# A change to a kernel

A Trainium2 kernel in Tile. Each change is traced through the code before it is run; then its result is given, and at the end why.

## The inputs

From the reference program:

~~~python
D_MODEL = 1024
BATCH = 1
SEQ = 512
DEPTH = 2
HEAD_DIM = 64
BLOCK = 128
A_Q_HEADS = 8
A_KV_HEADS = 2
A_WINDOW = 128
B_Q_HEADS = 8
B_KV_HEADS = 2
CMP_LEN = 32
CMP_STRIDE = 16
CMP_HIDDEN = 128
SLC_LEN = 64
N_SLC = 16
N_LOCAL_SLC = 2
B_WINDOW = 512
D_FF = 2816
CONV_WIDTH = 3
ROPE_THETA = 10000.0
EPS = 1e-6
TINY = 1e-30
A_WIDTH = A_Q_HEADS * HEAD_DIM
A_KV_WIDTH = A_KV_HEADS * HEAD_DIM
B_WIDTH = B_Q_HEADS * HEAD_DIM
B_KV_WIDTH = B_KV_HEADS * HEAD_DIM
N_NSA_GATES = 3 * B_Q_HEADS
IN_SIZES = (A_WIDTH, A_KV_WIDTH, A_KV_WIDTH,
            B_WIDTH, B_KV_WIDTH, B_KV_WIDTH, B_KV_WIDTH, B_KV_WIDTH, B_KV_WIDTH, B_KV_WIDTH,
            N_NSA_GATES, D_MODEL, D_MODEL)
IN_COLS = sum(IN_SIZES)
SSM_HEAD_DIM = 64
SSM_HEADS = D_MODEL // SSM_HEAD_DIM
SSM_WIDTH = SSM_HEADS * SSM_HEAD_DIM
SSM_GROUPS = 2
SSM_STATE = 128
SSM_CONV = 7
SSM_CHUNK = 128
ATTN_HEAD_DIM = 64
ATTN_HEADS = D_MODEL // ATTN_HEAD_DIM
ATTN_KV_HEADS = ATTN_HEADS // 4
WINDOW = 128
def setup_inputs(seed=0):
    out = dict(first_inputs(seed))
    for name, value in second_inputs(seed + 1).items():
        if name != "x":
            out[name + "_2"] = value
    return out
def setup_inputs(seed=0):
    import zlib
    import numpy as np
    out = dict(_drawn_inputs(seed))
    spreads = {}
    factors = {'cmp_b1': 3.645,
     'ffn_conv_b': 4.15,
     'conv_b_2': 8.0,
     'd_skip_2': 2.67,
     'attn_sink_2': 8.0,
     'ffn_conv_b_2': 8.0,
     'rel_bias_2': 2.743}
    for name, (base, spread) in spreads.items():
        noise = np.random.default_rng([zlib.crc32(name.encode()), seed]).standard_normal(out[name].shape)
        drawn = base * np.exp(spread * noise) if base else spread * noise
        out[name] = __import__('jax').numpy.asarray(drawn.astype(out[name].dtype))
    for name, factor in factors.items():
        out[name] = (out[name] * factor).astype(out[name].dtype)
    return out
~~~

## The kernel

This version passes the check below. Parts that the changes do not touch are left out, as marked.

~~~python
import math
from contextlib import ExitStack
import numpy as np
import concourse.bass as bass
import concourse.tile as tile
from concourse import mybir
from concourse._compat import with_exitstack
F32 = mybir.dt.float32
F32R = mybir.dt.float32r
I32 = mybir.dt.int32
AF = mybir.ActivationFunctionType
OP = mybir.AluOpType
AX = mybir.AxisListType
T = 512
D = 1024
KT = 8
FT = 22
CH = 8
# ... lines 19 to 23 left out
NWU, NKW = 13, 9
# ... lines 25 to 32 left out
def _plan():
# ... lines 34 to 63 left out
    for l in range(2):
# ... lines 65 to 74 left out
        for m in range(KT):
            proj("w_in", l, ga + 128 * m)
        for m in range(KT):
            for k in range(4):
                plan.append(("w_branch_a", l, k * 128, [(128 * m, 128)]))
        for m in range(KT):
            proj("w_in", l, gb + 128 * m)
        parts("w_branch_b", l, 0, 4, 3, range(NB))
        for m in range(NB, KT):
            parts("w_branch_b", l, 0, 4, 3, [m])
        for m in range(KT):
            proj("w_out", l, 128 * m)
        ffn("ffn_w_up", "ffn_w_down", l)
    for l in range(2):
# ... lines 89 to 103 left out
        parts("w_out_2", l, 0, KT, 4, range(NO))
        for m in range(NO, KT):
            parts("w_out_2", l, 0, KT, 4, [m])
        for m in range(KT):
            parts("w_out_2", l, KT, KT, 4, [m])
        ffn("w_up_2", "w_down_2", l)
    return plan
PLAN = _plan()
NTILES = len(PLAN)
assert NTILES % CH == 0
# ... lines 114 to 120 stand in the diff
        c, i = divmod(t, CH)
        o = 0
        for c0, n in cols:
            out[c, :, i, o:o + n] = arrs[name][l, r:r + 128, c0:c0 + n]
            o += n
    return out.reshape(NCHUNK, 128, CH * 128)
_CS = {}
def _consts():
    parts = []
    pos = 0
    def add(name, a):
        nonlocal pos
        a = np.asarray(a, np.float32)
        _CS[name] = (pos, a.shape[1])
        parts.append(a)
        pos += a.shape[1]
    p = np.arange(128)
    r, c = p[:, None], p[None, :]
    add("ident", np.eye(128))
# ... lines 140 to 198 left out
def trunk_kernel(ctx: ExitStack, tc: tile.TileContext, xT, positions, wts, cst_d, oh_d, rb_d, cw1_d,
# ... lines 200 to 203 left out
    V, A, G, PE = nc.vector, nc.scalar, nc.gpsimd, nc.tensor
    cpool = ctx.enter_context(tc.tile_pool(name="cpool", bufs=1))
    ppool = ctx.enter_context(tc.tile_pool(name="ppool", bufs=2))
    wpool = ctx.enter_context(tc.tile_pool(name="wpool", bufs=4))
# ... lines 208 to 210 left out
    def big(name, dt=F32):
        return pools["t"].tile([128, T], dt, tag="t", name=name)
    def small(n, name, bufs=2):
        return pools["s"].tile([128, n], F32, tag=name, name=name, bufs=bufs)
    banks, held = list(range(8)), {}
    def bank(name, hold=False):
        b = banks.pop(0)
        t = psum.tile([128, T], F32, tag=f"b{b}", name=name)
        if hold:
            held[id(t)] = (b, t)
        else:
            banks.append(b)
        return t
    def free(t):
        banks.append(held.pop(id(t))[0])
    busy = {"act": False}
    class Stream:
        LOAD, CONV = 7, 3
        def __init__(self):
            self.t = 0
            self.loaded = 0
            self.conved = 0
            self.raw = {}
# ... lines 234 to 239 stand in the diff
                r = wpool.tile([128, CH * 128], F32, tag="raw", name="wraw", bufs=4)
                nc.sync.dma_start(r, wts[c])
                self.raw[c] = r
                self.loaded += 1
        def conv(self, upto, later=False):
            while self.conved < min(upto, NCHUNK):
                c = self.conved
                r = self.raw.pop(c)
                h = wpool.tile([128, CH * 128], F32R, tag="wh", name="wh", bufs=4)
                lo = wpool.tile([128, CH * 128], F32R, tag="wl", name="wl", bufs=4)
                if BYV[c]:
                    self.subs.append((lo, r, h))
                else:
                    A.activation(lo, r, AF.Copy, scale=-1.0)
                    G.dma_start(out=lo, in_=wts[c], accum_op=OP.add)
                if busy["act"] and not BYV[c]:
                    G.tensor_copy(h, r)
                else:
                    A.activation(h, r, AF.Copy)
                self.hl[c] = (h, lo)
                self.conved += 1
            while len(self.subs) > (1 if later and BYV[self.conved - 1] else 0):
                lo, r, h = self.subs.pop(0)
                V.tensor_sub(lo, r, h.bitcast(F32))
        def defer(self, n, fn):
            self.later.append((self.t + n, fn))
        def due(self, t):
            while True:
                e = min(self.later, key=lambda e: e[0], default=None)
                if e is None or e[0] > t:
                    return
                self.later.remove(e)
                e[1]()
        def flush(self):
            self.due(NTILES + 1000)
# ... lines 275 to 290 stand in the diff
                    self.defer(1, f)
            self.defer(1, f)
    W = Stream()
    W.load(1)
    resid = {"d": xT}
    def load_x(x=None, m=None):
        x = [] if x is None else x
        for i in range(KT) if m is None else (m,):
            t = big("x")
            nc.sync.dma_start(t, resid["d"][:, i, :])
            x.append(t)
        return x
    def store_x(x, name):
        d = dpool.tile([128, KT, T], F32, name=name)
        for m in range(KT):
            nc.sync.dma_start(d[:, m, :], x[m])
        resid["d"] = d
    prm = {}
    def load_params(kind, l):
        n, src = (NP1, prm1_d) if kind == 1 else (NP2, prm2_d)
        t = ppool.tile([128, max(NP1, NP2)], F32, tag="prm", name="prm")
        nc.sync.dma_start(t[:, :n], src[l])
        prm[kind, l] = t
    load_params(1, 0)
# ... lines 315 to 318 left out
    ident = C("ident")
    ones = cpool.tile([128, 128], F32, name="ones")
    V.memset(ones, 1.0)
    epst = cpool.tile([128, 1], F32, name="epst")
    V.memset(epst, EPS)
    def split(h, lo, src, eng_l=None, scale=None):
        if scale is None:
            A.activation(h, src, AF.Copy)
            (eng_l or V).tensor_sub(lo, src, h.bitcast(F32))
        else:
            A.activation(h, src, AF.Identity, bias=0.0, scale=scale)
            V.scalar_tensor_tensor(lo, src, scale, h.bitcast(F32), op0=OP.mult, op1=OP.subtract)
    class Squares:
        def __init__(self, n=KT, late=False):
            self.n, self.late = n, late
            self.i = 0
            self.p = []
            self.stat = None
        def add(self, src, scale=1.0):
            q = big("sq")
            A.activation(q, src, AF.Square, scale=scale)
            if self.i < 2 or (self.late and self.i == self.n - 1):
                self.p.append(q)
            else:
                e = self.i % 2
                V.tensor_add(self.p[e], self.p[e], q)
            self.i += 1
            if self.i == self.n - (1 if self.late else 0):
                V.tensor_add(self.p[0], self.p[0], self.p.pop(1))
        def sums(self, upto):
            if self.stat is None:
                self.stat = bank("stat", True)
                self.done = 0
            for a in range(self.done, upto):
                for j in range(4):
                    PE.matmul(self.stat[:, 128 * a + j:128 * a + j + 1], self.p[a][:, 128 * j:128 * j + 128],
                              ones[:, 0:1], start=True, stop=True)
            self.done = upto
    def rstd_a(sq, n, act=False):
        sq.sums(len(sq.p))
        ps = sq.stat
        v = small(4, "var")
        V.tensor_reduce(v, ps[:, 0:128 * len(sq.p)].rearrange("p (a j) -> p j a", j=128)[:, 0:4, :], AX.X, OP.add)
        free(ps)
        r4 = small(4, "rs")
        if act:
            A.activation(v, v, AF.Sqrt, bias=epst, scale=1.0 / n)
            V.reciprocal(r4, v)
            return r4
        t4 = small(4, "rt")
        V.tensor_scalar(v, v, 1.0 / n, EPS, op0=OP.mult, op1=OP.add)
        V.tensor_scalar(r4.bitcast(I32), v.bitcast(I32), -0.5, float(0x5F3759DF), op0=OP.mult, op1=OP.add)
        for _ in range(3):
            V.tensor_mul(t4, r4, r4)
            V.scalar_tensor_tensor(t4, t4, -0.5, v, op0=OP.mult, op1=OP.mult)
            V.scalar_tensor_tensor(r4, t4, 1.5, r4, op0=OP.add, op1=OP.mult)
        return r4
    def warm_sqrt():
        A.activation(small(1, "warm"), epst, AF.Sqrt)
    def keep_warm(n):
        t = bank("warm")
        for _ in range(n):
            PE.matmul(t[:, 0:128], ones, ones, start=True, stop=True)
    def spread(r4):
        pb = bank("statb", True)
        for j in range(4):
            PE.transpose(pb[:, 128 * j:128 * j + 128], r4[:, j:j + 1].to_broadcast([128, 128]), ident)
        return pb
    def rstd_b(r4, name="R"):
        R = big(name)
        pb = spread(r4)
        V.tensor_copy(R, pb)
        free(pb)
# ... lines 392 to 400 stand in the diff
    def dense(keys, hs, evac):
        acc = bank("acc", True)
        n = len(hs)
        for k in range(n):
            mm3(acc, W.next(keys(k)), hs[k], k == 0, k == n - 1)
            if k < n - 1:
                yield
        late = evac(acc)
        free(acc)
        if late:
            late()
        yield
    def dense_parts(keys, hs, cut, evacs):
        accs = [bank("acc", True) for _ in evacs]
        n = len(hs)
        for a, b in ((0, cut), (cut, n)):
            for acc, evac in zip(accs, evacs):
                for k in range(a, b):
                    mm3(acc, W.next(keys(k)), hs[k], k == 0, k == n - 1)
                    if k == n - 1:
                        evac(acc)
                        free(acc)
# ... lines 423 to 438 stand in the diff
            for f in late:
                if f:
                    f()
            if after:
                after()
        W.defer(5, finish)
    def run(gen):
        for _ in gen:
            pass
    def run_some(gen, n):
# ... lines 449 to 455 stand in the diff
            hs.append((h, lo))
        return hs, sq, f
    def chain(*gens):
        for g in gens:
            yield from g
    LAG, NEAR = (0, 6, 9), (0, 4, 7)
    class Fill:
        def __init__(self, gen):
            self.gen = gen
        def step(self, n):
            for _ in range(n):
                if self.gen is None:
                    return
                try:
                    next(self.gen)
                except StopIteration:
                    self.gen = None
        def finish(self):
            if self.gen is not None:
                run(self.gen)
                self.gen = None
    def run_units(units, lags, fill, per, tail=0, prep=()):
        n = len(units)
        pend = {}
        prep = sorted(prep, key=lambda e: e[0])
        step = 0
        acc = 0.0
        while step < n + lags[-1] or pend:
            for _ in range(2):
                if prep and prep[0][0] <= step:
                    prep.pop(0)[1]()
            for k in reversed(range(len(lags))):
                u = step - lags[k]
                if 0 <= u < n:
                    for d, f in units[u][k]() or []:
                        pend.setdefault(step + d, []).append(f)
# ... lines 492 to 505 left out
        X[h] = t = big("X", F32R)
# ... lines 507 to 526 left out
    def head_units(h, score, ranges, order, vt, o, final):
# ... lines 528 to 530 left out
        def unit(j):
# ... lines 532 to 553 left out
            def Vv():
# ... lines 555 to 561 left out
                ps = hd.pop("ps")
# ... lines 563 to 577 left out
    def spread_pair(o):
        wide = o.pop("f")
        pb = bank("dsp", True)
# ... lines 581 to 583 left out
    def factor_pair(o):
        pb = o.pop("b")
# ... lines 586 to 594 left out
    def key(name, l, col=None):
        return lambda k: (name, l, 128 * k)
    rope = {}
    def rope_tables():
        posi = big("posi", I32)
        nc.sync.dma_start(posi, positions)
        yield
# ... lines 602 to 604 left out
        yield
        parts2pi = []
        rest = 2 * math.pi
        for bits in (8, 8, 8):
            e = math.frexp(rest)[1]
            c = math.floor(rest * 2.0 ** (bits - e)) / 2.0 ** (bits - e)
            parts2pi.append(c)
            rest -= c
        parts2pi.append(float(np.float32(rest)))
        MAGIC = 12582912.0
        k = big("kq")
        for sc in (4096.0, 1.0):
            V.tensor_scalar(k, ang, 1.0 / (2 * math.pi * sc), MAGIC, op0=OP.mult, op1=OP.add)
            V.tensor_scalar(k, k, -MAGIC, None, op0=OP.add)
            yield
            for c in parts2pi:
                V.scalar_tensor_tensor(ang, k, -c * sc, ang, op0=OP.mult, op1=OP.add)
                yield
        V.tensor_scalar(ang, ang, math.pi, -math.pi, op0=OP.min, op1=OP.max)
        yield
# ... lines 625 to 627 left out
        yield
        yield
        cs, sn = cpool.tile([128, T], F32, name="cosT"), cpool.tile([128, T], F32, name="sinT")
        A.activation(cs, neg, AF.Sin)
        A.activation(sn, ang, AF.Sin, scale=C("sign"))
        rope["cos"], rope["sin"] = cs, sn
    def layer1(l, x, hs, sq, gnext, side):
        P = prm[1, l]
        def pc(name):
            o, n = P1[name]
            return P[:, o:o + n]
        if l:
            store_x(x, f"xa{l}")
        win = key("w_in", l)
        cw1 = {}
        def load_cw1(kv):
            for q in range(4):
                t = big("cw1")
                nc.sync.dma_start(t.rearrange("p (i c) -> p i c", i=4), cw1_d[l, :, kv, 4 * q:4 * q + 4, :])
                cw1[kv, q] = t
        load_cw1(0)
        st = {}
        rt = rope_tables() if l == 0 else iter(())
        next(rt, None)
        def evac_r(name):
            def f(acc):
                t = big(name)
                V.tensor_mul(t, acc, st["R"])
                st[name] = t
            return f
        def proj(name):
            run(dense(win, hs, evac_r(name)))
        def swap(src):
            sw = big("swap")
            for b in range(4):
                o = b ^ 1
                nc.sync.dma_start(sw[32 * b:32 * b + 32, :], src[32 * o:32 * o + 32, :])
            return sw
        def rotate(src, sw, name):
            r = big(name)
            V.tensor_mul(r, src, rope["cos"])
            G.tensor_mul(sw, sw, rope["sin"])
            V.tensor_add(r, r, sw)
            return r
        def tokens(src, name):
            pt = bank("tok")
            for j in range(4):
                PE.transpose(pt[:, 128 * j:128 * j + 128], src[:, 128 * j:128 * j + 128], ident)
            return [value_parts(pt, s, name) for s in range(2)]
        cmp = {}
        def windows(src):
            out = []
            for g in range(2):
                t2 = big("t2")
                nc.sync.dma_start(t2[0:64, :], src[64 * g:64 * g + 64, :])
                nc.sync.dma_start(t2[64:128, 0:T - 1], src[64 * g:64 * g + 64, 1:T])
# ... lines 684 to 697 left out
        def hidden(kv, gt):
            ps = bank("hid")
# ... lines 700 to 744 left out
        def cmp_scores(i):
            ps = bank("sc")
# ... lines 747 to 780 left out
        X = {}
# ... lines 782 to 794 left out
        dense_group(win, hs, [evac_r(nm) for nm in ("kcb", "vcb", "ka", "qa0")], sq, st, x, after)
# ... lines 796 to 837 left out
        def gates():
# ... lines 839 to 843 left out
            g3 = gt.rearrange("p (i n) -> p i n", i=4)
# ... lines 845 to 849 left out
            def f(acc):
                t = big("gx")
                V.tensor_mul(t, acc, st["R"])
                A.activation(t, t, AF.Tanh, scale=0.5)
                store[m] = t
            return f
        def mixa_evac(m):
            def f(acc):
                t = ta.pop(m)
                V.scalar_tensor_tensor(t, t, 1.0, acc, op0=OP.add, op1=OP.mult)
                mx[m] = t
# ... lines 861 to 865 left out
        def split_pair(ot, dst):
            h, lo = big("oh", F32R), big("ol", F32R)
# ... lines 868 to 870 left out
        def halves(name):
            if half:
                return half.pop()
            t = big(name)
            half.append(t[:, 256:512])
            return t[:, 0:256]
        def score_of(h, X, K, mask, k0, init, nm, den, last):
            def f(i):
                b0 = k0(i)
                w = 128 * (i + 1 - b0)
                col = 2 * i + h % 2
                sp = bank("sp")
                scores(sp, w, X[h], K[h // 4], i, 128 * b0)
                if last and i == 3:
                    del X[h]
                p = big("p") if mask.shape[1] > 256 else halves("p")
                V.tensor_tensor_reduce(p[:, 0:w], sp[:, 0:w], mask[:, mask.shape[1] - w:], -0.125, init, OP.add, OP.min,
                                       nm[:, col:col + 1])
                A.activation(p[:, 0:w], p[:, 0:w], AF.Exp, bias=nm[:, col:col + 1], scale=-1.0,
                             accum_out=den[:, col:col + 1])
                return p, b0
# ... lines 892 to 897 left out
        for a in range(4):
            nm, den = small(8, "nm", bufs=8), small(8, "den", bufs=8)
            o = {}
            def fin(a=a, o=o, nm=nm, den=den):
# ... lines 902 to 906 left out
                def scale():
# ... lines 908 to 931 left out
        for a in range(4):
            acc = {}
            for br, (kk, vv) in enumerate((("s", vs), ("w", vw))):
# ... lines 935 to 946 left out
                def join(a, acc):
                    g = a // 2
                    pc_ = bank("oc")
                    for i in range(4):
                        PE.matmul(pc_[:, 128 * i:128 * i + 128],
# ... lines 952 to 956 left out
                    G.tensor_add(t, t, acc[1].pop("t"))
                for e in range(2):
                    h = 2 * a + e
                    units += head_units(
                        h, score_of(h, X, kS[kk], C("maskC"), lambda i: 0, BIG, nm, den, br == 1),
# ... lines 962 to 967 left out
        ms = []
        def mixb_evac(m):
            def f(acc):
                t = tb.pop(m)
                V.scalar_tensor_tensor(t, t, 1.0, acc, op0=OP.add, op1=OP.mult)
                V.tensor_add(t, t, mx.pop(m))
                h, lo = big("mh", F32R), big("ml", F32R)
                split(h, lo, t)
                ms.append((h, lo))
            return f
        hs.clear()
        busy["act"] = False
        run(dense_parts(key("w_branch_b", l), obT, 3, [mixb_evac(m) for m in range(NB)]))
# ... lines 981 to 1003 stand in the diff
        cw, cb = pc("cw"), pc("cb")
        def conv(idx, name):
            def f(acc):
                u = big("u")
                V.tensor_mul(u, acc, st3["R"])
                def late():
                    c = big("c")
                    A.activation(c, u, AF.Identity, bias=cb[:, idx:idx + 1], scale=cw[:, 88 + idx:89 + idx])
                    V.scalar_tensor_tensor(c[:, 1:T], u[:, 0:T - 1], cw[:, 44 + idx:45 + idx], c[:, 1:T],
                                           op0=OP.mult, op1=OP.add)
                    V.scalar_tensor_tensor(c[:, 2:T], u[:, 0:T - 2], cw[:, idx:idx + 1], c[:, 2:T], op0=OP.mult,
                                           op1=OP.add)
                    st3[name] = c
                return late
            return f
        def pair(i):
            if l == 0 and i > 2:
                side.step(1)
            if i == 0:
                dense_group(key("ffn_w_up", l), hs, [conv(0, "a0"), conv(FT, "v0"), conv(1, "a1"),
                                                     conv(FT + 1, "v1")],
                            sq3, st3, x)
                x.clear()
            elif i > 1:
                run(dense(key("ffn_w_up", l), hs, conv(i, f"a{i}")))
                run(dense(key("ffn_w_up", l), hs, conv(FT + i, f"v{i}")))
            later(i, gated)
        def gated(i):
            a, v = st3.pop(f"a{i}"), st3.pop(f"v{i}")
# ... lines 1033 to 1040 stand in the diff
            def ev(acc):
                if hf == 0:
                    y = big("y")
                    A.activation(y, acc, AF.Copy)
                    ys.append(y)
                else:
                    y = ys[ev.m]
                    V.tensor_add(y, y, acc)
                    sq4.add(y)
                    ev.m += 1
            ev.m = 0
# ... lines 1052 to 1069 stand in the diff
    def product(acts, i, a, v):
        V.tensor_mul(a, a, v)
        yield
        h, lo = big("ah", F32R), big("al", F32R)
        A.activation(h, a, AF.Copy)
        yield
        V.tensor_sub(lo, a, h.bitcast(F32))
        acts[i] = (h, lo)
    def later(i, gated):
        for j in () if i < 2 else (0, 1, 2) if i == 2 else (i,):
            for n, fn in at(GA + GB * j if i == 2 else GA, GC, pieces_of(gated(j), 4)):
                W.defer(n, fn)
    class Acts:
        def __init__(self, acts, k0):
            self.acts, self.k0 = acts, k0
        def __len__(self):
            return 11
        def __getitem__(self, k):
            return self.acts[self.k0 + k]
        def clear(self):
            for k in range(11):
                del self.acts[self.k0 + k]
    def ffn_order(pair, down):
        for i in range(FT):
            if i == 13:
# ... lines 1095 to 1114 stand in the diff
        oh = big("oh")
        nc.sync.dma_start(oh[0:33, :], oh_d)
        rb = small(16, "rb", bufs=2)
        nc.sync.dma_start(rb[0:32, :], rb_d)
        V.memset(rb[32:33, :], NEG)
        yield
        ps = bank("btab")
        PE.matmul(ps[0:16, :], rb[0:33, :], oh[0:33, :], start=True, stop=True)
        tb_ = big("btab")
        V.tensor_copy(tb_[0:16, :], ps[0:16, :])
        for h in range(16):
            nc.sync.dma_start(bias_d[h], tb_[h:h + 1, None, :].to_broadcast([1, 128, T]))
            yield
    masks = []
    def mask_tiles():
        for name in ("gt", "lt"):
            t = cpool.tile([128, 128], F32R, name=f"mask_{name}")
            A.activation(t, C(name), AF.Copy)
            masks.append(t)
    def layer2(l, x, hs, sq, gnext):
        P = prm[2, l]
        def pc(name):
            o, n = P2[name]
            return P[:, o:o + n]
        store_x(x, f"xs{l}")
        win = key("w_in_2", l)
        st = {}
        cw, cb = pc("cw"), pc("cb")
        def conv_evac(idx, name, wait=1, then=None):
            def f(acc):
                u = big("u")
                V.tensor_mul(u, acc, st["R"])
                def late():
                    c = big("c")
                    A.activation(c, u, AF.Identity, bias=cb[:, idx:idx + 1], scale=cw[:, 36 + idx:37 + idx])
                    t = big("ct")
                    A.activation(t, u, AF.Copy, scale=cw[:, idx:idx + 1])
                    G.tensor_add(c[:, 3:T], c[:, 3:T], t[:, 0:T - 3])
                    def taps():
                        for k in (1, 2, 4, 5, 6):
                            d = k - 3
                            lo, hi = max(0, -d), min(T, T - d)
                            V.scalar_tensor_tensor(c[:, lo:hi], u[:, lo + d:hi + d],
                                                   cw[:, 12 * k + idx:12 * k + idx + 1], c[:, lo:hi], op0=OP.mult,
                                                   op1=OP.add)
                        def silu():
                            A.activation(c, c, AF.Silu)
                            st[name] = c
                            if then:
                                W.defer(14, lambda: then(c))
                        W.defer(7, silu)
                    W.defer(wait, taps)
                return late
            return f
        def raw_evac(name, scale=None):
            def f(acc):
                t = big(name)
                if scale is None:
                    V.tensor_mul(t, acc, st["R"])
                else:
                    V.scalar_tensor_tensor(t, acc, scale, st["R"], op0=OP.mult, op1=OP.mult)
                st[name] = t
            return f
        dense_group(win, hs, [conv_evac(m, nm, w, th) for m, nm, w, th in (
            (8, "B0", 5, lambda c: b_tokens(0, c)), (9, "B1", 21, lambda c: b_tokens(1, c)),
            (10, "C0", 37, None), (11, "C1", 53, None))], sq, st, None if l else x)
# ... lines 1181 to 1221 left out
        def decays():
            dtt, adt = st.pop("dtt"), st.pop("adt")
            ps = bank("dec")
# ... lines 1225 to 1283 left out
            def f(acc):
                t = big("z")
                V.scalar_tensor_tensor(t, acc, 0.5, st["R"], op0=OP.mult, op1=OP.mult)
                th = big("zt")
                A.activation(th, t, AF.Tanh)
                V.scalar_tensor_tensor(t, th, 1.0, t, op0=OP.add, op1=OP.mult)
                sz[m] = t
            return f
        X, K, kT, kx = {}, {}, [None, None], []
# ... lines 1293 to 1297 left out
            def f(acc):
                t = kT[m] = big("k")
                V.tensor_mul(t, acc, st["R"])
                if m == 0:
                    p = pieces_of(stack_k(K, 0, lambda: kT[0]), 4) + head(0) + head(1)
                else:
                    p = []
                    kx.extend(pieces_of(stack_k(K, 1, lambda: kT[0]), 4))
                for i, fn in enumerate(p):
                    W.defer(1 + i, fn)
# ... lines 1308 to 1313 left out
        def advance(prev, c, g, d, xw):
            ps = bank("stp")
# ... lines 1316 to 1328 left out
        def chunk_group(c, g):
            u = {}
            t0 = 128 * c
            def S0():
                u["am"] = []
                for hb in range(2):
                    h0 = 8 * g + 4 * hb
                    am = []
                    for part in dt["adt"]:
# ... lines 1338 to 1343 left out
                        for hh in range(4):
                            A.activation(t[:, 128 * hh:128 * hh + 128], C("ge"), AF.Copy,
                                         scale=part[:, c, 1, h0 + hh:h0 + hh + 1])
# ... lines 1347 to 1355 left out
            def S():
# ... lines 1357 to 1361 left out
                ms = []
# ... lines 1363 to 1397 left out
            def Vv():
# ... lines 1399 to 1421 left out
                def norm_c(q):
# ... lines 1423 to 1425 left out
                    h, lo = big("sh", F32R), big("sl", F32R)
# ... lines 1427 to 1436 left out
        ysT, rest = [None] * 8, []
# ... lines 1438 to 1454 left out
            def f(acc):
                t = big("v")
                V.tensor_mul(t, acc, st["R"])
                def tokens():
                    pt = bank("vtp")
                    for j in range(4):
                        PE.transpose(pt[:, 128 * j:128 * j + 128], t[:, 128 * j:128 * j + 128], ident)
                    for s in range(2):
                        vtok[2 * m + s] = value_parts(pt, s, "vtok")
                    if m == 1:
                        hs.clear()
                W.defer(3, tokens)
            return f
        def res_evac(m):
            def f(acc):
                V.tensor_add(x[m], x[m], acc)
# ... lines 1471 to 1478 left out
        bias = {}
# ... lines 1480 to 1491 left out
        for a in range(8):
            nm, den = small(8, "nm", bufs=8), small(8, "den", bufs=8)
            o = {}
            def fin(a=a, o=o, nm=nm, den=den):
# ... lines 1496 to 1499 left out
                def scale():
# ... lines 1501 to 1503 left out
                def back():
                    h, lo = big("oh", F32R), big("ol", F32R)
# ... lines 1506 to 1517 left out
        hs, sq2, fprep = prep(x, pc("n2"))
        def res2_evac(m):
            def f(acc):
                V.tensor_add(x[m], x[m], acc)
                fprep(m)
                sq2.add(x[m])
# ... lines 1524 to 1531 left out
        def conv3(idx):
            def f(acc):
                u = big("u")
                V.tensor_mul(u, acc, st3["R"])
                def late():
                    c = big("c")
                    A.activation(c, u, AF.Identity, bias=fb[:, idx:idx + 1], scale=fw[:, 22 + idx:23 + idx])
                    V.scalar_tensor_tensor(c[:, 1:T], u[:, 0:T - 1], fw[:, idx:idx + 1], c[:, 1:T], op0=OP.mult,
                                           op1=OP.add)
                    V.scalar_tensor_tensor(c[:, 0:T - 1], u[:, 1:T], fw[:, 44 + idx:45 + idx], c[:, 0:T - 1],
                                           op0=OP.mult, op1=OP.add)
                    A.activation(c, c, AF.Silu)
                    st3[f"a{idx}"] = c
                return late
            return f
        def up_evac(i):
            def f(acc):
                t = big("up")
                V.tensor_mul(t, acc, st3["R"])
                st3[f"v{i}"] = t
# ... lines 1552 to 1563 left out
        def down(hf):
            xsr = Acts(acts, 11 * hf)
            kk = lambda k: ("w_down_2", l, (11 * hf + k) * 128)
            if hf == 0:
                x[:] = load_x()
            def ev(acc):
# ... lines 1570 to 1591 left out
        R = spread(rstd_a(nx["sq"], D, act=True))
# ... lines 1593 to 1596 left out
    def gqa_score(h, X, K, bias, nsink, nm, den):
        def f(i):
            b0, b1 = max(0, i - 1), min(3, i + 1)
            w = 128 * (b1 - b0 + 1)
            o0 = 128 * (b0 - (i - 1))
            col = 2 * i + h % 2
            if i == 0 and h:
                bias.pop(h - 1)
                bias["load"](h + 1)
            sp = bank("sp")
            scores(sp, w, X[h], K[h // 4], i, 128 * b0)
            if i == 3:
                del X[h]
            p = big("p")
            V.tensor_tensor_reduce(p[:, 0:w], sp[:, 0:w], bias[h][:, o0:o0 + w], -1.0, nsink[:, h:h + 1], OP.add,
                                   OP.min, nm[:, col:col + 1])
            A.activation(p[:, 0:w], p[:, 0:w], AF.Exp, bias=nm[:, col:col + 1], scale=-1.0,
                         accum_out=den[:, col:col + 1])
            return p, b0
# ... lines 1616 to 1620 left out
    with tc.tile_pool(name="spool1", bufs=2) as pools["s"]:
        x = []
        hs, sq, f = prep(x, col(1, 0, P1, "g1")())
        keep_warm(NWU)
        for m in range(KT):
            load_x(x, m)
            if m % 2:
                W.load((m + 3) // 2)
            if m == 5:
                nc.sync.dma_start(cst, cst_d)
        for m in range(KT):
            if m % 2 == 0:
                W.conv(m // 2 + 1)
            f(m)
        load_params(1, 1)
        side = Fill(bias_table())
        x, hs, sq = layer1(0, x, hs, sq, col(1, 1, P1, "g1"), side)
        load_params(2, 0)
        x, hs, sq = layer1(1, x, hs, sq, col(2, 0, P2, "n1"), side)
    with tc.tile_pool(name="spool2", bufs=2) as pools["s"]:
        load_params(2, 1)
        mask_tiles()
        x, hs, sq = layer2(0, x, hs, sq, col(2, 1, P2, "n1"))
        layer2(1, x, hs, sq, None)
_WEIGHTS = ["w_in", "w_branch_a", "w_branch_b", "w_out", "ffn_w_up", "ffn_w_down", "w_in_2", "w_out_2",
            "w_up_2", "w_down_2"]
def _arrays(inputs):
    A = {k: np.asarray(v) for k, v in inputs.items()}
    prm = _params(A)
    return {
        "xT": np.ascontiguousarray(A["x"][0].T.reshape(KT, 128, T).transpose(1, 0, 2)),
        "positions": np.ascontiguousarray(np.broadcast_to(A["positions"].astype(np.int32), (128, T))),
        "wts": _pack_weights({k: A[k] for k in _WEIGHTS}),
        "cst": CONST,
# ... lines 1655 to 1660 left out
def kernel(**inputs):
# ... lines 1662 to 1665 left out
    for name, a in _arrays(inputs).items():
        arrays[f"in_{name}"] = a
        args.append(nc.dram_tensor(f"in_{name}", a.shape, mybir.dt.from_np(a.dtype), kind="ExternalInput").ap())
    args.append(nc.dram_tensor("outT", (128, KT, T), F32, kind="ExternalOutput").ap())
# ... lines 1670 to 1673 left out
    return np.ascontiguousarray(o.transpose(2, 1, 0).reshape(1, T, D))
~~~

## The check

Each version is built for the chip and then run in the instruction-level simulator with its race detector on. The run must end, and the outputs must be finite and agree with the reference within bounds. A version can fail by a data race, a semaphore race, a deadlock, NaN or inf, wrong values, a read of memory that it has not written, or a refusal by the build. The simulator fills memory that was never written with NaN and refuses most reads of bytes that still belong to an earlier tile. Tile gives a tile its slot at its first write; tiles of one tag take their slots in the order in which the code first writes them, while other ready work may be reordered; a deadlock over slots is found when the kernel is built. The race detector takes semaphore waits and drains, with what follows from them, as order. Queue order serves between TensorE's matmuls and transposes, except in the row-tile case below; on another engine it does not order a compute instruction's write after an earlier compute instruction's read, whatever the distance. It also counts as data races, when nothing orders them, two engines on one PSUM bank and 32-partition quadrant, reads included; two matmuls from different row tiles of one tiling mode into one bank and quadrant; and two Pool instructions in which different Q7 cores both read or both write the same 16 partitions, the cores being counted from each operand's start partition. A wait on an engine's compute instruction covers its earlier compute instructions. Most reads of SBUF or PSUM bytes last written under another tensor's name are refused, padding included.

## Change 1, to the kernel above

~~~diff
--- before.py
+++ after.py
@@ -114,7 +114,7 @@
 NCHUNK = NTILES // CH
 _UP = ("ffn_w_up", "w_up_2", "ffn_w_down", "w_down_2")
 _FF = [all(t[0] in _UP for t in PLAN[CH * c:CH * c + CH]) for c in range(NCHUNK)]
-BYV = [c < 8 or all(_FF[max(0, c - 3):c + 1]) for c in range(NCHUNK)]
+BYV = [c < 8 or all(_FF[max(0, c - 7):c + 1]) for c in range(NCHUNK)]
 def _pack_weights(arrs):
     out = np.zeros((NCHUNK, 128, CH, 128), np.float32)
     for t, (name, l, r, cols) in enumerate(PLAN):
@@ -234,6 +234,7 @@
             self.hl = {}
             self.later = []
             self.subs = []
+            self.holding = False
         def load(self, upto):
             while self.loaded < min(upto, NCHUNK):
                 c = self.loaded
@@ -275,16 +276,19 @@
         def next(self, key):
             self.due(self.t)
             c, i = divmod(self.t, CH)
-            if i == 0:
-                self.load(c + self.LOAD)
-                self.conv(c + self.CONV + 1, self.conved < NCHUNK - 1)
-                self.hl.pop(c - 1, None)
+            if i == 0 and not self.holding:
+                self.release(c - 1)
             name, l, r, cols = PLAN[self.t]
             assert (name, l, r) == key[:3], (PLAN[self.t], key)
             self.t += 1
             h, lo = self.hl[c]
             s = slice(128 * i, 128 * i + 128)
             return h[:, s], lo[:, s]
+        def release(self, c):
+            self.load(c + 1 + self.LOAD)
+            self.conv(c + self.CONV + 2, self.conved < NCHUNK - 1)
+            for d in [d for d in self.hl if d <= c]:
+                del self.hl[d]
         def drip(self, gen):
             def f():
                 if next(gen, self) is not self:
@@ -392,9 +396,14 @@
         return R
     def rstd(sq, n, name="R"):
         return rstd_b(rstd_a(sq, n), name)
-    def mm3(acc, w, x, first, last):
+    class Tiles(list):
+        rest = None
+    HA, HB = slice(0, T // 2), slice(T // 2, T)
+    def mm3(acc, w, x, first, last, cs=None):
         wh, wl = w
         xh, xl = x
+        if cs is not None:
+            acc, xh, xl = acc[:, cs], xh[:, cs], xl[:, cs]
         PE.matmul(acc, wh, xh, start=first, stop=False)
         PE.matmul(acc, wl, xh, start=False, stop=False)
         PE.matmul(acc, wh, xl, start=False, stop=last)
@@ -423,16 +432,41 @@
                     yield
     def dense_group(keys, hs, evacs, sq, store, x=None, after=None):
         accs = [bank("acc", True) for _ in range(4)]
-        n = len(hs)
-        for k in range(n):
-            for acc in accs:
-                mm3(acc, W.next(keys(k)), hs[k], k == 0, k == n - 1)
-            if x is not None and k < 4:
-                sq.add(x[2 * k])
-                sq.add(x[2 * k + 1])
-        r4 = rstd_a(sq, D)
+        n = KT
+        r4 = []
+        if hs.rest is None:
+            for k in range(n):
+                for acc in accs:
+                    mm3(acc, W.next(keys(k)), hs[k], k == 0, k == n - 1)
+                if x is not None and k < 4:
+                    sq.add(x[2 * k])
+                    sq.add(x[2 * k + 1])
+            r4.append(rstd_a(sq, D))
+        else:
+            c0 = W.t // CH
+            ws = {}
+            for k in range(n):
+                for a, acc in enumerate(accs):
+                    ws[k, a] = W.next(keys(k))
+                    W.holding = True
+                    mm3(acc, ws[k, a], hs[k], k == 0, k == n - 1, HA)
+                next(hs.rest, None)
+            for k in range(n):
+                for a, acc in enumerate(accs):
+                    mm3(acc, ws[k, a], hs[k], k == 0, k == n - 1, HB)
+                next(hs.rest, None)
+                if k % 2 and k < n - 1:
+                    W.release(c0 + k // 2)
+                if 3 <= k < 7:
+                    sq.add(x[2 * k - 6])
+                    sq.add(x[2 * k - 5])
+            run(hs.rest)
+            hs.rest = None
+            W.holding = False
+            W.defer(2, lambda: r4.append(rstd_a(sq, D)))
         def finish():
-            store["R"] = rstd_b(r4)
+            busy["act"] = False
+            store["R"] = rstd_b(r4[0])
             late = [ev(acc) for acc, ev in zip(accs, evacs)]
             for acc in accs:
                 free(acc)
@@ -449,7 +483,7 @@
         for _ in range(n):
             next(gen)
     def prep(x, gcol, late=False):
-        hs, sq = [], Squares(late=late)
+        hs, sq = Tiles(), Squares(late=late)
         def f(m):
             h, lo = big("h", F32R), big("hl", F32R)
             split(h, lo, x[m], scale=gcol[:, m:m + 1])
@@ -981,23 +1015,23 @@
         for m in range(NB, KT):
             run(dense(key("w_branch_b", l), obT, mixb_evac(m)))
         obT.clear()
-        sq2 = Squares(late=True)
+        sq2 = Squares(KT - 2)
         ys = []
         def out_evac(acc):
             y = big("y")
             sq2.add(acc, 0.5)
             A.activation(y, acc, AF.Copy, scale=0.5)
             ys.append(y)
+        def out_half(m, q, acc, cs):
+            if cs is HA:
+                ys.append(big("y"))
+            A.activation(q[:, cs], acc[:, cs], AF.Square, scale=0.5)
+            A.activation(ys[m][:, cs], acc[:, cs], AF.Copy, scale=0.5)
         x = load_x()
-        for m in range(KT):
-            g = dense(key("w_out", l), ms, out_evac)
-            if m == KT - 1:
-                run_some(g, 4)
-                sq2.sums(1)
-                warm_sqrt()
-            run(g)
+        for m in range(KT - 2):
+            run(dense(key("w_out", l), ms, out_evac))
+        hs, sq3 = seam(key("w_out", l), ms, 2, out_half, sq2, 3, x, ys, pc("g2"), pc("g3"))
         ms.clear()
-        hs, sq3 = post_norm(x, ys, pc("g2"), sq2, pc("g3"), side)
         store_x(x, f"xf{l}")
         st3 = {}
         acts = {}
@@ -1033,8 +1067,12 @@
             A.activation(a, a, AF.Gelu_apprx_tanh)
             yield
             yield from product(acts, i, a, v)
-        sq4 = Squares(late=True)
+        sq4 = Squares(KT - 1)
         ys = []
+        nxt = []
+        def down_half(m, q, acc, cs):
+            V.tensor_add(ys[m][:, cs], ys[m][:, cs], acc[:, cs])
+            A.activation(q[:, cs], ys[m][:, cs], AF.Square)
         def down(hf):
             xsr = Acts(acts, 11 * hf)
             kk = lambda k: ("ffn_w_down", l, (11 * hf + k) * 128)
@@ -1052,18 +1090,15 @@
             if hf:
                 hs.clear()
                 xn.extend(load_x())
-            for m in range(KT):
-                g = dense(kk, xsr, ev)
-                if hf and m == KT - 1:
-                    run_some(g, 6)
-                    sq4.sums(1)
-                    warm_sqrt()
-                run(g)
+            for m in range(KT - hf):
+                run(dense(kk, xsr, ev))
+            if hf:
+                nxt.extend(seam(kk, xsr, 1, down_half, sq4, 5, xn, ys, pc("g4"), gnext()))
             xsr.clear()
         xn = []
         ffn_order(pair, down)
         x = xn
-        hs, sq = post_norm(x, ys, pc("g4"), sq4, gnext(), side)
+        hs, sq = nxt
         if l:
             side.finish()
         return x, hs, sq
@@ -1095,20 +1130,101 @@
                 down(0)
             pair(i)
         down(1)
-    def post_norm(x, ys, gcol, sq, gnext, side):
-        r4 = rstd_a(sq, D, act=True)
-        keep_warm(3)
-        R = spread(r4)
-        keep_warm(NKW)
-        hs, sqn, f = prep(x, gnext)
-        for m in range(KT):
-            y = ys[m]
-            V.scalar_tensor_tensor(y, y, gcol[:, m:m + 1], R, op0=OP.mult, op1=OP.mult)
-            (V if m % 2 == 0 else G).tensor_add(x[m], x[m], y)
-            if m:
-                f(m - 1)
-        f(KT - 1)
-        free(R)
+    def seam(keys, src, tiles, evac, sq, when, x, ys, gcol, gnext):
+        n = len(src)
+        hs, sqn, _ = prep(x, gnext)
+        p0 = sq.p[0]
+        q = [big("sq") for _ in range(tiles)]
+        stat = {id(HA): bank("stat", True), id(HB): bank("stat", True)}
+        late = KT - tiles
+        def sums(cs, a, t):
+            for j in range(2):
+                o = cs.start + 128 * j
+                PE.matmul(stat[id(cs)][:, 2 * a + j:2 * a + j + 1], t[:, o:o + 128], ones[:, 0:1], start=True,
+                          stop=True)
+        def rstd_half(cs):
+            ps = stat[id(cs)]
+            v, r = small(4, "var"), small(4, "rs")
+            V.tensor_reduce(v[:, 0:2], ps[:, 0:2 * tiles + 2].rearrange("p (a j) -> p j a", j=2), AX.X, OP.add)
+            free(ps)
+            A.activation(v[:, 0:2], v[:, 0:2], AF.Sqrt, bias=epst, scale=1.0 / D)
+            V.reciprocal(r[:, 0:2], v[:, 0:2])
+            return r
+        def spread_half(r):
+            pb = bank("statb", True)
+            for j in range(2):
+                PE.transpose(pb[:, 128 * j:128 * j + 128], r[:, j:j + 1].to_broadcast([128, 128]), ident)
+            return pb
+        def halves(cs, R):
+            for m in range(KT + 1):
+                if m < KT:
+                    V.scalar_tensor_tensor(ys[m][:, cs], ys[m][:, cs], gcol[:, m:m + 1], R[:, 0:T // 2],
+                                           op0=OP.mult, op1=OP.mult)
+                    (G if m % 2 and m > 1 else V).tensor_add(x[m][:, cs], x[m][:, cs], ys[m][:, cs])
+                if m:
+                    if cs is HA:
+                        hs.append((big("h", F32R), big("hl", F32R)))
+                    h, lo = hs[m - 1]
+                    split(h[:, cs], lo[:, cs], x[m - 1][:, cs], scale=gnext[:, m - 1:m])
+                if m == KT:
+                    free(R)
+                yield
+        busy["act"] = True
+        ws, chunk = [], []
+        for t in range(tiles):
+            acc = bank("acc", True)
+            for k in range(n):
+                chunk.append(W.t // CH)
+                ws.append(W.next(keys(k)))
+                W.holding = True
+                mm3(acc, ws[-1], src[k], k == 0, k == n - 1, HA)
+                if t == tiles - 1 and k == n - 2:
+                    sums(HA, 0, p0)
+                    sums(HB, 0, p0)
+                    for a in range(tiles - 1):
+                        sums(HA, 1 + a, q[a])
+                    warm_sqrt()
+            evac(late + t, q[t], acc, HA)
+            free(acc)
+        first = None
+        for i in range(tiles * n):
+            t, k = divmod(i, n)
+            if k == 0:
+                acc = bank("acc", True)
+            mm3(acc, ws[i], src[k], k == 0, k == n - 1, HB)
+            if k == n - 1:
+                evac(late + t, q[t], acc, HB)
+                free(acc)
+            if i + 1 < tiles * n and chunk[i + 1] > chunk[i]:
+                W.release(chunk[i])
+            if i + 1 == when:
+                sums(HA, tiles, q[-1])
+                r = rstd_half(HA)
+            if i + 1 == when + 6:
+                first = halves(HA, spread_half(r))
+                run_some(first, 2)
+        run_some(first, 1)
+        W.holding = False
+        def rest():
+            for a in range(tiles):
+                sums(HB, 1 + a, q[a])
+            r = rstd_half(HB)
+            next(first)
+            yield
+            next(first)
+            yield
+            second = halves(HB, spread_half(r))
+            next(first)
+            yield
+            next(first)
+            yield
+            run(first)
+            yield
+            run_some(second, 2)
+            yield
+            for _ in second:
+                yield
+        hs.rest = rest()
         return hs, sqn
     bias_d = dpool.tile([16, 128, T], F32, name="bias_d")
     def bias_table():
~~~

### Trace

1. Hunks in order.
- `BYV` looks back 7 chunks instead of 3, which changes how `wl` is made for some chunks.
- `Stream` gains `holding` and `release(c)`, touching tags `raw`, `wh` and `wl` (4 slots each).
- `Tiles` carries `rest`. `mm3` takes a column slice.
- `dense_group` runs as two half passes when `hs.rest` is set, and the statistic is deferred by 2.
- `prep` returns `Tiles`.
- The `w_out` tail becomes `seam` with 2 tiles. `store_x(x, f"xf{l}")` stays below it.
- The `ffn_w_down` tail becomes `seam` with 1 tile.
- `post_norm` is replaced by `seam`: two `stat` banks, `acc`, half-width `statb`, `var`/`rs`, and a generator `rest`.

2. `BYV`. More chunks take `A.activation(lo, r, AF.Copy, scale=-1.0)` plus the accumulating DMA. That gives the tile minus its rounded copy, the same residual that the `tensor_sub` gives. The DMA goes from GpSimd, as the Trainium skill's DMA page requires for accumulation, and Tile orders it after the activation on `lo`. Only the route to the value changes.

3. `release` against the old code. At chunk c the old lines did `load(c+7)`, `conv(c+4)`, pop c-1. `release(c-1)` does `load(c+7)`, `conv(c+4)`, then deletes entries up to c-1. These are identical.

4. Weight slots in `dense_group`. Does a held chunk lose its slot? The printed projection blocks are multiples of 8 tiles, so let the group start at chunk c0, offset 0. The first `next` runs before `holding` is set, so c0..c0+3 are converted. The HA pass reads 32 tiles, exactly c0..c0+3. In the HB pass, k=1 ends the reads of c0 and then `W.release(c0)` converts c0+4 into its slot. k=3 and k=5 do c0+1 and c0+2. After k=7 the flag is cleared, and the next call releases c0+3. No chunk is read after its successor's first write.

5. Weight slots in `seam`. For `w_out`, 16 tiles cover chunks C and C+1; `chunk[8] > chunk[7]` releases C after HB i=7. For the down tile, n=11 from offset 5 puts 3 tiles in C and 8 in C+1; after i=2, C is released. C+1 is released by the next unheld `next`. The four converted chunks suffice.

6. Squares. `Squares(KT - 2)` gets 6 adds and the sixth merges `p[1]` into `p[0]`. `Squares(KT - 1)` gets 7 and merges likewise. `sums(HA, 0, p0)` fills columns 0..1, the `q` tiles columns 2 upward, and the reduce reads `0:2 * tiles + 2`: 6 columns for 2 tiles, 4 for 1. Every column is written before its reduce: `sums(HA, tiles, q[-1])` stands just above `rstd_half(HA)`, and `rest` sums the HB columns of the `q` tiles above its own call.

7. Generator `first` is created when i+1 equals `when + 6`: 9 of 16, or 11 of 11. Both are reached. Steps m=0,1 run there and m=2 after the loop, so `hs` then has entries 0 and 1. At return only the HA columns of x[0], x[1] and x[2] have had their `tensor_add`.

8. Does `hs` run ahead of the HA matmuls? k=0 uses hs[0]; resume 1 makes hs[2]; resume 2, hs[3]; resume 3, hs[4]; resume 4, hs[5]; resume 5, hs[6] and hs[7]. Each exists in time. `second` has run m=0..3 by the end of HA, so hs[0..2] have their HB half, and each HB k resumes once more. At k=3, step m=7 is done before `sq.add(x[0])`. `run(hs.rest)` drains the remainder.

9. PSUM banks. In the group, 4 accumulators are held. `stat[HB]` plus R of `first` makes 6. After `stat` is freed, R of `second` again makes 6. That leaves two of 8 for the rotation. The halves of one bank are never accumulated in two open groups: HA of each accumulator ends at k=7 before HB's `start`, so clearing the bank's bits loses nothing.

10. Operands. The new PSUM reads are on V and A only; G adds SBUF halves. Each `scalar_tensor_tensor` has one PSUM tensor, `R[:, 0:T // 2]`, whose 256 columns `spread_half` wrote. The half-written `var` and `rs` are read only in 0:2.

11. What reads `x` between `seam` and `rest`? The removed `post_norm` finished every `tensor_add(x[m], ...)` before returning. In the new code the next lines are `ms.clear()` and `store_x(x, f"xf{l}")`, which does `nc.sync.dma_start(d[:, m, :], x[m])` for all m at once and sets `resid["d"] = d`. `rest` is advanced only in `dense_group`, reached later from `pair(0)`. Tile keeps traced order on x[m], so the later add waits for the store (a write after a read) and the store takes the old bytes.

12. By numbers for l=0: `xf0[:, 0..2, 0:256]` is updated; `xf0[:, 0..2, 256:512]` and all of `xf0[:, 3..7, :]` still hold the input of `load_x()`. Only 768 of 4096 columns per partition include the branch's normed output.

13. Is the stored copy used? `pair(0)` calls `x.clear()` after the group, and `down(1)` does `xn.extend(load_x())` from `resid["d"]`. The correct in-SBUF x is discarded and the stale residual goes on. The FFN input itself is right, since `hs` comes from x in `rest`.

14. The same happens at the down seam. Layer1 l=1 opens with `store_x(x, f"xa{l}")` and layer2 with `store_x(x, f"xs{l}")`, both before their `dense_group`. Layer1's `x = load_x()` then lacks most of the previous FFN output. How layer2 reloads is left out; the loss at `xf0` stands anyway.

15. Could this surface as a race or an unwritten read? All of x was written by the loads and the stores are ordered by semaphores, so the bytes are finite and owned. The slot count of tag `t` is left out. During `down(0)` 16 `hs`, at least 22 `acts` and 8 `ys` tiles live together, more than either seam holds, so slots are an unlikely earlier failure.

16. Weighing. The weight slots, banks and half-pass order hold on the printed lines. The stores ahead of `rest` drop most residual updates on every schedule, and those updates are normed vectors scaled by g2 and g4, far beyond rounding. The forecast is a run that ends with finite outputs that disagree with the reference.

Verdict before the run: it gives wrong values (chance of passing: 4 in 100).

### Result

The version deadlocked.

~~~text
DeadlockException: Deadlock detected!
Tile prm_7071 (needed by I-7072, InstDMACopy from kernel.py::316) is waiting for a slot of tag 'prm' (without tag= or offset=, a tile's tag is its name) of pool 'ppool' (bufs=2); all of that tag's slots are held by prm_174, prm_73.
If the tiles on a line above must be live at the same time, raise bufs= for their tag or give some of them another tag.
  line 1786, in kernel: with tile.TileContext(nc) as tc:
~~~

## Trying a fix

`prm_7071` is the third `prm` tile and finds both slots held. In code order `prm_73` is `prm[1, 0]`, `prm_174` is `prm[1, 1]`, and `prm_7071` belongs to `load_params(2, 0)`. Change 1's `hs.rest = rest()` leaves layer 0's `gcol` reads of `g4` unfinished until layer 1's `dense_group`. The sync queue meets the parameter load first; behind it stand the `xa1` stores, for whose reads the `rest` additions wait. That closes a cycle. `load_params(2, 1)` repeats it with `prm[1, 1]`. A repair must load parameters after `rest` has drained, which also needs no third buffer. The stores of steps 11 to 14, `xa1`, `xf{l}` and `xs0`, have the same premature position and must follow their groups, before `x` is cleared.

~~~diff
--- before.py
+++ after.py
@@ -671,6 +671,4 @@
             o, n = P1[name]
             return P[:, o:o + n]
-        if l:
-            store_x(x, f"xa{l}")
         win = key("w_in", l)
         cw1 = {}
@@ -828,4 +826,7 @@
                 sw[nm] = swap(st[nm])
         dense_group(win, hs, [evac_r(nm) for nm in ("kcb", "vcb", "ka", "qa0")], sq, st, x, after)
+        if l:
+            store_x(x, f"xa{l}")
+            load_params(2, 0)
         x = None
         for j in range(1, 4):
@@ -1033,5 +1034,4 @@
         hs, sq3 = seam(key("w_out", l), ms, 2, out_half, sq2, 3, x, ys, pc("g2"), pc("g3"))
         ms.clear()
-        store_x(x, f"xf{l}")
         st3 = {}
         acts = {}
@@ -1058,4 +1058,5 @@
                                                      conv(FT + 1, "v1")],
                             sq3, st3, x)
+                store_x(x, f"xf{l}")
                 x.clear()
             elif i > 1:
@@ -1253,5 +1254,4 @@
             o, n = P2[name]
             return P[:, o:o + n]
-        store_x(x, f"xs{l}")
         win = key("w_in_2", l)
         st = {}
@@ -1295,4 +1295,7 @@
             (8, "B0", 5, lambda c: b_tokens(0, c)), (9, "B1", 21, lambda c: b_tokens(1, c)),
             (10, "C0", 37, None), (11, "C1", 53, None))], sq, st, None if l else x)
+        store_x(x, f"xs{l}")
+        if l == 0:
+            load_params(2, 1)
         x = None
         run(dense(win, hs, raw_evac("dt")))
@@ -1752,10 +1755,8 @@
         side = Fill(bias_table())
         x, hs, sq = layer1(0, x, hs, sq, col(1, 1, P1, "g1"), side)
-        load_params(2, 0)
-        x, hs, sq = layer1(1, x, hs, sq, col(2, 0, P2, "n1"), side)
+        x, hs, sq = layer1(1, x, hs, sq, lambda: col(2, 0, P2, "n1")(), side)
     with tc.tile_pool(name="spool2", bufs=2) as pools["s"]:
-        load_params(2, 1)
         mask_tiles()
-        x, hs, sq = layer2(0, x, hs, sq, col(2, 1, P2, "n1"))
+        x, hs, sq = layer2(0, x, hs, sq, lambda: col(2, 1, P2, "n1")())
         layer2(1, x, hs, sq, None)
 _WEIGHTS = ["w_in", "w_branch_a", "w_branch_b", "w_out", "ffn_w_up", "ffn_w_down", "w_in_2", "w_out_2",
~~~

Each parameter load now follows the last read of the tile it replaces and precedes its own first use. Each store follows the final additions, so its DRAM copy carries the whole residual. No buffer is added; `x` tiles live slightly longer. The lambdas put off the call of `col` until `gnext()` is called. The main risks are left-out lines that use `x` or `gnext` early, and an unseen slot cycle of tag `t`. A pass is more likely than not. Chance of passing: 72 in 100.

The patched version passed the check.

The patched version passed, so the loads and stores moved behind the drained `rest` cure the fault; it was not run on a chip. No run tested the store moves apart. "A repair must load parameters after `rest` has drained" is too strong: `bufs=3` on `ppool` might end the deadlock, space permitting, though it would leave the stores too early. The patch keeps both seams and gives up early issue of both loads. That the lambdas were needed rests on left-out `col`.

## Why change 1 failed

The rule is that a new tile of a full tag waits for every read and write of the tile whose slot it takes, including those written later in the code. It deadlocks when one of those uses in turn needs something ordered behind the new tile's first write. The message names the waiting tile and the two holders; the rest of the cycle is read from the code. Before the change, `post_norm` had finished its `gcol` reads before it returned to the lines that load parameters.

The second rule is that a store takes the bytes of its place in the code. Tile makes a later `tensor_add` wait for it and does not bring the sum into the stored copy. The finished additions of `post_norm` protected these lines as well.

On a chip. The build stops while the instructions are being ordered, so no program exists and nothing reaches a chip.

The trace in hindsight. Step 15 went wrong. It asked only about tag `t`, judged slots "an unlikely earlier failure", and never counted `ppool`. Step 16 then forecast a run that ends. No step visited `load_params(2, 0)`, although step 11 had already asked what lies between `seam` and `rest`; it followed the readers of `x` and not those of `gcol`.

The printed code showed the full tag and the late reads: `tc.tile_pool(name="ppool", bufs=2)`, two loads before `layer1(0, ...)`, a third directly after it, and `gcol` inside `halves`.

The second fault, steps 11 to 14, stands on the code, and 768 of 4096 columns is the right count for `xf0`. Its wrong values were not run, because the build stopped first. The patched version does not have it, since the `xa`, `xf` and `xs` stores now stand after the `dense_group` call that drains `rest`.

To carry over. When a change moves the tail of a function into a generator that runs after the function returns, list every tile the tail still reads or writes, parameter tiles included. For each one, check whether a new tile of the same tag is first written before the generator is drained, against that tag's `bufs`, and whether a store reads the tile before the tail has updated it.
